# A change to a kernel

A Trainium2 kernel in Tile. Each change is traced through the code before it is run; then its result is given, and at the end why.

## The inputs

From the reference program:

~~~python
D_MODEL = 1024
BATCH = 1
SEQ = 2048
DEPTH = 1
D_INNER = 2 * D_MODEL
GLA_WIDTH = D_INNER // 2
MLSTM_WIDTH = D_INNER - GLA_WIDTH
GLA_HEADS = 4
GLA_KEY_WIDTH = GLA_WIDTH // 2
GLA_DK = GLA_KEY_WIDTH // GLA_HEADS
GLA_DV = GLA_WIDTH // GLA_HEADS
GLA_GATE_RANK = 16
GLA_GATE_TAU = 16.0
MLSTM_HEADS = 4
MLSTM_DH = MLSTM_WIDTH // MLSTM_HEADS
QKV_BLOCK = 4
QKV_NBLOCKS = MLSTM_WIDTH // QKV_BLOCK
CONV_WIDTH = 4
CHUNK = 64
EPS = 1e-6
SPLIT_SIZES = (GLA_KEY_WIDTH, GLA_KEY_WIDTH, GLA_WIDTH, GLA_WIDTH, GLA_GATE_RANK, MLSTM_WIDTH, MLSTM_WIDTH)
PROJ_WIDTH = sum(SPLIT_SIZES)
kernel_name = "hymba_style_gla_mlstm_hybrid"
_first_inputs = setup_inputs
_narrow_inputs = setup_inputs
~~~

The reference program's inputs, by name, type and shape:

~~~text
x: float32 [1, 2048, 1024]
norm_g: float32 [1024]
w_in: float32 [1024, 5136]
w_gla_gate_up: float32 [16, 512]
b_gla_gate: float32 [512]
gla_norm_g: float32 [4, 256]
conv_w: float32 [4, 1024]
conv_b: float32 [1024]
w_q_m: float32 [256, 4, 4]
w_k_m: float32 [256, 4, 4]
w_v_m: float32 [256, 4, 4]
w_igate: float32 [3072, 4]
b_igate: float32 [4]
w_fgate: float32 [3072, 4]
b_fgate: float32 [4]
mlstm_norm_g: float32 [4, 256]
mlstm_skip: float32 [1024]
w_out: float32 [2048, 1024]
final_norm_g: float32 [1024]
~~~

## The kernel

This version passes the check below. Parts that the changes do not touch are left out, as marked.

~~~python
from contextlib import ExitStack
import concourse.bass as bass
import concourse.tile as tile
from concourse import mybir
from concourse.bass import ds
from concourse.masks import make_identity
from concourse._compat import with_exitstack
from concourse.bass_isa import ReduceOp
F32 = mybir.dt.float32
I32 = mybir.dt.int32
F32R = mybir.dt.float32r
BF16 = mybir.dt.bfloat16
# ... lines 13 to 15 left out
P = 128
S = 2048
D = 1024
TB = 512
NB = S // TB
NC = TB // P
KT = D // P
# ... lines 23 to 32 left out
class Order:
    def __init__(self):
        self.t = 0.0
        self.done = set()
        self.att = []
        self.active = []
        self.free = [0.0, 0.0]
    def wait(self):
        while self.free[0] > self.t:
            yield self.free[0] - self.t
    def hold(self, drain):
        self.free = [self.free[1], self.t + drain]
    def run(self, proj, width):
        proj = [proj, 0.0, None, 0]
        while True:
            while self.att and sum(st[3] for st in self.active) + self.att[0][1] <= width:
                g, n = self.att.pop(0)
                self.active.append([g, 0.0, None, n])
            for st in self.active + [proj]:
                if st[0] is None or st[1] > self.t or (st[2] is not None and st[2] not in self.done):
                    continue
                self.step(st)
                break
            else:
                live = [st for st in self.active + [proj] if st[0] is not None]
                if not live:
                    return
                due = [st[1] for st in live if st[2] is None or st[2] in self.done]
                assert due, [st[2] for st in live]
                self.t = min(due)
            self.active = [st for st in self.active if st[0] is not None]
    def step(self, st):
        try:
            r = next(st[0])
        except StopIteration:
            st[0] = None
            return
        st[1], st[2] = self.t, None
        if isinstance(r, str):
            st[2] = r
        elif isinstance(r, tuple):
            st[1], st[2] = self.t + r[1], r[0]
        elif r:
            st[1] = self.t + r
@with_exitstack
def fast_path(ctx, tc, inside, xT, x, w_fm, w_v, w_r, wqT, wkT, wvT, wv, wg, w_up, b_g,
              norm_g, gla_g, conv_w, conv_b, b_if, ml_g, skip, w_out, fin_g, out):
    nc = tc.nc
    od = Order()
    mk = lambda es, n, bufs, **k: es.enter_context(tc.tile_pool(name=n, bufs=bufs, **k))
    dram = mk(ctx, "dram", 1, space=bass.MemoryType.DRAM)
    u_dr = dram.tile([NB, KT, 2, P, TB], F32, name="u_dr")
    o_dr = dram.tile([S // P, P, 2 * KT, P], F32, name="o_dr")
    const = mk(ctx, "const", 1)
    ctx.enter_context(tc.manual_schedule(engines={mybir.EngineType.PE}))
    ident = const.tile([P, P], F32, name="ident")
    make_identity(nc, ident)
    ones = const.tile([P, P], F32, name="ones")
    nc.vector.memset(ones, 1.0)
    tri = const.tile([P, P], F32, name="tri")
    nc.gpsimd.affine_select(out=tri, in_=ones, pattern=[[1, P]], compare_op=ALU.is_ge,
                            fill=0.0, base=0, channel_multiplier=-1)
    trib = tri.unsqueeze(1).broadcast_to([P, NC, P])
    nhalf = const.tile([P, 1], F32, name="nhalf")
    nc.vector.memset(nhalf, -0.5)
    rstd = const.tile([P, S // P], F32, name="rstd")
    f1 = const.tile([P, 1], F32, name="f1")
    f2 = const.tile([P, 1], F32, name="f2")
    def mm(o, l, r, start, stop, **k):
        n = o.free_size()
        od.t += max(n, 256) / 2400.0 if l.dtype == F32R else max(4 * n, 64) / 2400.0
        nc.tensor.matmul(o, l, r, start=start, stop=stop, **k)
    def mm3(o, l, r, start, stop):
        (lh, ll), (rh, rl) = l, r
        mm(o, lh, rh, start, False)
        mm(o, lh, rl, False, False)
        mm(o, ll, rh, False, stop)
    def tr(o, i):
        od.t += 0.107
        nc.tensor.transpose(o, i, ident)
    def after(chain):
# ... lines 114 to 119 stand in the diff
        nc.gpsimd.tensor_tensor(dst, a, nhalf.broadcast_to([P, n]), op=ALU.pow)
    def log_sig(dst, src, tmp, absin, **ab):
        nc.scalar.activation(tmp, absin, AF.Abs, **ab)
        nc.scalar.activation(tmp, tmp, AF.Exp, scale=-1.0)
        nc.scalar.activation(tmp, tmp, AF.Ln, bias=1.0)
    class Proj:
        AHEAD = 5
        def __init__(self, es, blocks):
            self.up = mk(es, "up", 1, side="right")
            self.wp = mk(es, "wp", 1, side="right")
            self.ps = mk(es, "ps_p", 2, space=PSUM, side="right")
            self.blocks = blocks
            self.ng = self.up.tile([P, KT], F32, name="ng")
            nc.sync.dma_start(self.ng, norm_g)
            self.pieces = []
            for _, _, jobs in blocks:
                for grp in jobs:
                    n = 2 if grp[0][0] == "fm" else 4
# ... lines 138 to 159 stand in the diff
                    n = 2 * nv
                    r3 = raw[:, :n].rearrange("p (k n) -> p k n", n=nv)
# ... lines 162 to 173 stand in the diff
            wo[k, j] = (hi, lo)
        def slot(self, tag, bufs):
            return self.up.tile([P, 512], F32R, name="t_" + tag, tag=tag, bufs=bufs)
        def early(self):
            xk = [self.slot("xk", 2) for i in range(2)] + [self.slot("uhs", 2) for i in range(2)]
            for i in range(2):
# ... lines 180 to 190 stand in the diff
            ss = self.up.tile([P, NC, 2], F32, name="ss", bufs=2)
            for t in range(NC):
                for q in range(2):
                    xt = self.up.tile([P, 512], F32, name="xtok", bufs=1)
                    nc.sync.dma_start(xt, x[b * NC + t, :, 512 * q:512 * q + 512])
                    nc.scalar.activation(xt, xt, AF.Square, accum_out=ss[:, t, q:q + 1])
            s1 = self.up.tile([P, NC], F32, name="s1")
            nc.vector.tensor_tensor(s1, ss[:, :, 0], ss[:, :, 1], op=ALU.add)
            rsqrt(self.up, rstd[:, b * NC:(b + 1) * NC], s1, NC, 1.0 / D, "rsa")
        def diag(self, b):
            self.dg = self.up.tile([P, NC, P], F32, name="dg")
            nc.vector.tensor_tensor(self.dg, ident.unsqueeze(1).broadcast_to([P, NC, P]),
                                    rstd[:, b * NC:(b + 1) * NC].unsqueeze(2).broadcast_to([P, NC, P]), op=ALU.mult)
        def bcast(self):
            pr = ps_t.tile([P, TB], F32, name="pr", tag="pt")
            mm(pr, ones, self.dg.rearrange("p c t -> p (c t)"), True, True)
            self.R = self.up.tile([P, TB], F32, name="R", bufs=2)
            nc.scalar.copy(self.R, pr)
        def start(self):
            self.xs = []
            for k in range(KT):
                if k % 2 == 0:
                    x2 = gp.tile([P, 2, TB], F32, name="xk0", tag="qp" if k < 6 else "zs", bufs=3)
                xk = x2[:, k % 2, :]
                nc.sync.dma_start(xk, xT[0, :, k, :])
                if k in (0, 1):
                    self.fetch(k + 1)
                self.xs.append(xk)
            for k in range(KT):
                uu = gp.tile([P, TB], F32, name="uu0", tag="th", bufs=2)
                nc.vector.tensor_scalar(uu, self.xs[k], self.ng[:, k:k + 1], None, op0=ALU.mult)
                self.usplit(k, uu)
                self.uready[k] = 0.0
        def scale0(self):
            pr = ps_t.tile([P, NC, 2], F32, name="prs", tag="pt")
            for k in range(KT):
                nc.gpsimd.tensor_tensor(self.xs[k], self.xs[k], self.xs[k], op=ALU.mult)
                for t in range(NC):
                    mm(pr[:, t, :], self.xs[k][:, t * P:(t + 1) * P], ones[:, 0:2], k == 0 and t == 0, k == KT - 1 and t == NC - 1)
            rsqrt(self.up, rstd[:, 0:NC], pr[:, :, 0], NC, 1.0 / D, "rsa")
            self.diag(0)
        def usplit(self, k, uu):
            hi = self.up.tile([P, TB], F32R, name=f"uh{k}")
            lo = self.up.tile([P, TB], F32R, name=f"ul{k}")
            nc.scalar.copy(hi, uu)
            nc.vector.tensor_tensor(lo, uu, hi.bitcast(F32), op=ALU.subtract)
            self.u[k] = (hi, lo)
        def uspill(self, b, k):
            xk = self.up.tile([P, TB], F32, name="xk", bufs=2)
# ... lines 240 to 248 stand in the diff
            hi = self.up.tile([P, TB], F32R, name=f"uh{k}")
            lo = self.up.tile([P, TB], F32R, name=f"ul{k}")
            nc.sync.dma_start(hi.bitcast(F32), u_dr[b, k, 0])
            nc.sync.dma_start(lo.bitcast(F32), u_dr[b, k, 1])
            self.u[k] = (hi, lo)
            self.uready[k] = od.t + 3.0
        def stream(self):
            self.start()
            pc = 0
            for bi, (b, new, jobs) in enumerate(self.blocks):
# ... lines 259 to 269 stand in the diff
                            yield from od.wait()
                            self.bcast()
                            od.hold(1.5)
                        if 0 <= gi - 5 < KT:
                            self.uspill(nxt[0], gi - 5)
                    for need in grp[0][2] if isinstance(grp[0][2], list) else [grp[0][2]]:
                        if need:
                            yield need
                    for j in grp:
                        if hasattr(j[3], "pre"):
                            j[3].pre(b)
                    if grp[0][0] == "fm":
                        g = len(grp)
                        pp = [self.ps.tile([P, TB], F32, name="pp", tag="pp") for j in grp]
                        for k in range(KT):
                            if first:
                                yield max(0.0, self.uready[k] - od.t)
# ... lines 287 to 293 stand in the diff
                                c = slice((k % 4) * P, (k % 4 + 1) * P)
                                mm(pp[i], hi[:, c], uh, k == 0, False)
                                mm(pp[i], hi[:, c], ul, False, False)
                                mm(pp[i], lo[:, c], uh, False, k == KT - 1)
                                yield 0
                            if last and nxt:
                                self.uload(nxt[0], k)
                            elif last:
                                self.wsplit(*self.wo[4 + k], *[self.up.tile([P, TB], F32R, name=f"u{c}{k}") for c in "hl"])
                        pc += 2 * g
# ... lines 304 to 312 stand in the diff
                        _, h, _, drain = grp[0]
                        nv = DV + 16 if h == 0 else DV
                        for t in range(NC):
                            pv = self.ps.tile([P, TB], F32, name="pv", tag="pp")
                            ts_ = slice(t * P, (t + 1) * P)
                            for k in range(KT):
# ... lines 319 to 325 stand in the diff
                                mm(pv[:, :nv], uh[:, ts_], hi[:, c], k == 0, False)
                                mm(pv[:, :nv], ul[:, ts_], hi[:, c], False, False)
                                mm(pv[:, :nv], uh[:, ts_], lo[:, c], False, k == KT - 1)
                                yield 0
                            drain(b, t, pv)
                        pc += 4
            py = [self.ps.tile([P, TB], F32, name="py", tag="pp") for j in range(2)]
            self.fetch(len(self.pieces))
            for k, j in self.wo:
                y_mm(py[j], 0, k, j, k == KT, False)
                yield 0
            py2.append(py)
    def silu2(pool, dst, src, R=None):
        if R is not None:
            z = pool.tile([P, TB], F32, name="zr", tag="th", bufs=2)
            nc.vector.tensor_tensor(z, src, R, op=ALU.mult)
            src = z
        th = pool.tile([P, TB], F32, name="th", bufs=2)
        nc.scalar.activation(th, src, AF.Tanh, scale=0.5)
        nc.vector.scalar_tensor_tensor(dst, th, 1.0, src, op0=ALU.add, op1=ALU.mult)
    def spill(b, k0, ost):
        for e in range(2):
            nc.sync.dma_start(o_dr[b * NC:(b + 1) * NC, :, k0 + e, :].rearrange("c p t -> p c t"),
                                ost[:, e, :].rearrange("p (c t) -> p c t", t=P))
    left = ctx.enter_context(ExitStack())
    right = ctx.enter_context(ExitStack())
    cst = mk(left, "cst", 1)
    gp = mk(left, "gp", 1)
    sp = mk(left, "sp", 2)
    ps_o = mk(left, "ps_o", 2, space=PSUM)
    ps_u = mk(right, "ps_u", 2, space=PSUM, side="right")
    ps_t = mk(left, "ps_t", 2, space=PSUM)
    wvs = cst.tile([P, KT, P], F32, name="wvs")
    wqk = cst.tile([P, KT, P], F32, name="wqk")
    weff = cst.tile([P, 2 * KT, 32], F32, name="weff")
    sel = cst.tile([P, 8], F32, name="sel")
    sm = {}
    for n, ap, sh in (("mlg", ml_g, [P, KT]), ("skp", skip, [P, KT]), ("cw", conv_w, [P, KT, 4]),
                      ("cb", conv_b, [P, KT]), ("bif", b_if, [P, 8])):
        sm[n] = cst.tile(sh, F32, name=n)
        nc.gpsimd.dma_start(sm[n], ap)
    mlg, skp, cw, cb, bif = (sm[n] for n in ("mlg", "skp", "cw", "cb", "bif"))
    nc.vector.tensor_scalar(mlg, mlg, 0.5, None, op0=ALU.mult)
    nc.vector.tensor_scalar(skp, skp, 0.25, None, op0=ALU.mult)
    dfl = cst.tile([P, NB, NC, H], F32, name="dfl")
    msc = cst.tile([P, NB * NC + 1, H], F32, name="msc")
    nc.vector.memset(msc[:, 0, :], 0.0)
    Tm = [cst.tile([P, 2, 258], F32, name=f"Tm{h}") for h in range(H)]
    xm, xpair, cm, zsm, gts = {}, {}, {}, {}, {}
    drains = {}
    def xm_drain(t):
        def f(b, pp):
            if t % 2 == 0:
                xpair[t // 2] = gp.tile([P, 2, TB + 4], F32, name=f"xm{t // 2}", tag=f"x{t // 2}")
            xt = xpair[t // 2][:, t % 2, :]
            if b == 0:
                nc.vector.memset(xt[:, 0:4], 0.0)
            else:
                nc.vector.tensor_copy(xt[:, 0:4], xm[t][1])
            if b == 0:
                nc.vector.tensor_tensor(xt[:, 4:], pp, pj.R0, op=ALU.mult)
            else:
                nc.scalar.copy(xt[:, 4:], pp)
            hl = sp.tile([P, 4], F32, name=f"hl{t}", bufs=1)
            if b < NB - 1:
                nc.vector.tensor_copy(hl, xt[:, TB:TB + 4])
            xm[t] = (xt, hl)
            ca = gp.tile([P, TB], F32, name="ca", tag="ca", bufs=2)
            nc.scalar.activation(ca, xt[:, 4:], AF.Identity, scale=cw[:, t, 3:4], bias=cb[:, t:t + 1])
            for j in range(3):
                nc.vector.scalar_tensor_tensor(ca, xt[:, 1 + j:1 + j + TB], cw[:, t, j:j + 1], ca, op0=ALU.mult, op1=ALU.add)
            ct = gp.tile([P, TB], F32, name=f"c{t}")
            silu2(gp, ct, ca)
            cm[t] = ct
            if t == KT - 1:
                od.done.add(f"x{b}")
        return f
    def zneed(b, h):
        return f"m{b}_{h - 3}" if h >= 3 else (f"m{b - 1}_{h + 1}" if b else None)
    def zm_drain(t):
        def f(b, pp):
            if t % 2 == 0:
                zsm[b, t // 2] = gp.tile([P, 2, TB], F32, name="zs", bufs=3)
            silu2(gp, zsm[b, t // 2][:, t % 2, :], pp, pj.R0 if b == 0 else None)
            if t % 2:
                od.done.add(f"z{b}_{t // 2}")
        return f
    m_blocks = []
    for b in range(NB):
        g = []
        need = lambda t: f"m{b - 1}_{t // 2}" if b else None
# ... lines 417 to 419 left out
    def setup():
# ... lines 421 to 426 left out
        for half in range(2):
            h0 = 4 * half
            wgs = gp.tile([P, 3, 4, 8], F32, name="wgs", tag="ctk", bufs=2)
            nc.gpsimd.dma_start(wgs, wg.rearrange("p (a t) e -> p a t e", a=3)[:, :, h0:h0 + 4, :])
            wT = {}
            for n, ap, tg, bf in (("q", wqT, "C", 2), ("k", wkT, "v1", 2), ("v", wvT, "A", 2)):
                wT[n] = gp.tile([P, 4, P], F32, name="wT" + n, tag=tg, bufs=bf)
# ... lines 434 to 449 left out
    def gates(b):
# ... lines 451 to 462 left out
        nc.scalar.copy(pgs, pg)
# ... lines 464 to 476 left out
        nc.vector.scalar_tensor_tensor(lf, f, 0.0, ab, op0=ALU.min, op1=ALU.subtract)
# ... lines 478 to 489 left out
        nc.vector.tensor_tensor(a, G[:, :, 0:4], bb[:, 0], op=ALU.subtract)
# ... lines 491 to 498 left out
        nc.vector.tensor_tensor(wk, a, M, op=ALU.subtract)
        nc.scalar.activation(wk, wk, AF.Exp)
        ga = sp.tile([P, NC, H], F32, name="ga")
        nc.vector.tensor_tensor(ga, msc[:, m0:m0 + NC], M, op=ALU.subtract)
# ... lines 503 to 508 left out
        nc.vector.tensor_tensor(dfl[:, b], M, a, op=ALU.subtract)
# ... lines 510 to 527 left out
    def mattn(b, h):
        yield f"x{b}"
        yield 4.0
        qp = gp.tile([P, 2, TB], F32, name="qp", tag="qp", bufs=3)
        ost = gp.tile([P, 2, TB], F32, name="ost", bufs=2)
        for e in range(2):
# ... lines 534 to 537 left out
            nc.scalar.copy(qp[:, e, :], pq)
# ... lines 539 to 543 left out
        for c in range(NC):
            cs = slice(c * P, (c + 1) * P)
            for e in range(2):
                mm(pa[:, cs], cm[2 * h + e][:, cs], qp[:, e, cs], e == 0, e == 1)
        A = gp.tile([P, NC, P], F32, name="A", bufs=2)
# ... lines 549 to 554 left out
        def prep_v(p):
            pv = ps_t.tile([P, 2, 2, P], F32, name="pmv", tag="pt")
            v1 = gp.tile([P, 2, 258], F32, name="v1", tag="v1", bufs=2)
# ... lines 558 to 566 left out
        def prep_c(p):
            pv = ps_t.tile([P, 2, 2, P], F32, name="pmc", tag="pt")
            ctk = gp.tile([P, 2, 2, P], F32, name="ctk", tag="ctk", bufs=2)
# ... lines 570 to 574 left out
            nc.scalar.copy(ctk, pv)
        if (b, h) != (0, 0):
            yield f"mm{b}_{h - 1}" if h else f"mm{b - 1}_{H - 1}"
# ... lines 578 to 584 left out
        on = {}
        for c in range(NC):
            cs = slice(c * P, (c + 1) * P)
            first = b == 0 and c == 0
            last = b == NB - 1 and c == NC - 1
            if not first:
                C = gp.tile([P, 2, 258], F32, name="C", tag="C", bufs=2)
                nc.scalar.activation(C, T, AF.Copy, scale=ga[:, c, h:h + 1])
            v1, ctk = kv[c]
            if not last:
                for e in range(2):
                    pu = ps_u.tile([P, 258], F32, name="pmu", tag="pu")
                    mm(pu, ctk[:, e, :], v1, True, True)
                    if first:
                        nc.scalar.copy(T[:, e, :], pu)
# ... lines 600 to 618 left out
            o = gp.tile([P, DV], F32, name="on", bufs=4)
# ... lines 620 to 628 left out
        od.done.add(f"mm{b}_{h}")
        if f"z{b}_{h}" not in od.done:
            yield f"z{b}_{h}"
# ... lines 632 to 639 left out
        od.done.add(f"m{b}_{h}")
# ... lines 641 to 660 left out
    nc.vector.tensor_tensor(upk[64:80, :], wup, upk[0:16, :].bitcast(F32), op=ALU.subtract)
    vv, zz, bc, ebs, qq, kk, rts = {}, {}, {}, {}, {}, {}, {}
    def v_drain(h):
        def f(b, t, pv):
            if t == 0:
                vv[b, h] = gp.tile([P, NC, DV], F32, name="v", tag="qp", bufs=3)
                if h == 0:
                    rts[b] = gp.tile([P, NC, 16], F32, name="rt")
            nc.scalar.copy(vv[b, h][:, t, :], pv[:, :DV])
# ... lines 670 to 674 left out
    def z_drain(h, e):
        def f(b, pp):
            if e == 0:
                zz[b, h] = gp.tile([P, 2, TB], F32, name="zs", bufs=3)
            silu2(gp, zz[b, h][:, e, :], pp)
            if e:
                od.done.add(f"za{b}_{h}")
        return f
    def q_drain(h):
        def pre(b):
            eb = gp.tile([P, TB], F32, name="eb", tag=f"c{2 + 3 * (h % 2)}")
            nc.scalar.activation(eb, bc[b, h], AF.Exp, scale=-1.0 / TAU)
            ebs[b, h] = eb
        def f(b, pp):
            qq[b, h] = gp.tile([P, TB], F32, name="qt", tag=f"c{1 + 3 * (h % 2)}")
# ... lines 690 to 692 left out
    def k_drain(h):
# ... lines 694 to 697 left out
        def f(b, pp):
            kk[b, h] = gp.tile([P, TB], F32, name="kt", tag=f"c{0 + 3 * (h % 2)}")
            nc.vector.tensor_tensor(kk[b, h], pp, bc[b, h], op=ALU.mult)
            od.done.add(f"k{b}_{h}")
# ... lines 702 to 704 left out
    for b in range(NB):
        prev = lambda h: f"a{b}_{h - 3}" if h >= 3 else (f"a{b - 1}_{h + 1}" if b else f"m{NB - 1}_{h + 1}")
        prev2 = lambda h: f"a{b}_{h - 2}" if h >= 2 else (f"a{b - 1}_{h + 2}" if b else f"m{NB - 1}_{h + 1}")
# ... lines 708 to 713 left out
    def ggates(b):
# ... lines 715 to 722 left out
        nc.vector.tensor_tensor(rstk[32:48, :], prr[0:16, :], rstk[0:16, :].bitcast(F32), op=ALU.subtract)
        od.hold(1.5)
        yield 2.0
        prs = [gp.tile([P, 2, TB + 4], F32, name=f"bc{p}", tag=f"x{p}") for p in range(2)]
# ... lines 727 to 749 left out
    def gattn(b, h):
        yield f"k{b}_{h}"
# ... lines 752 to 757 left out
        for c in range(NC):
            cs = slice(c * P, (c + 1) * P)
            mm(pa[:, cs], kt[:, cs], qt[:, cs], True, True)
            tr(pt[:, cs], kt[:, cs])
        A = gp.tile([P, NC, P], F32, name="A", bufs=2)
        nc.vector.tensor_tensor(A, pa.rearrange("p (c t) -> p c t", t=P), trib, op=ALU.mult)
        ktk = gp.tile([P, TB], F32, name="ktk", tag="ca", bufs=2)
        nc.scalar.copy(ktk, pt)
        ost = gp.tile([P, 2, TB], F32, name="ost", bufs=2)
        od.hold(1.5)
        od.hold(1.5)
        yield 1.6
        ons = {}
        for c in range(NC):
            cs = slice(c * P, (c + 1) * P)
            i = c % 2
            first = b == 0 and c == 0
            if not first:
                Sx = gp.tile([P, DV], F32, name="Sx", tag="v1", bufs=2)
                if c == 0:
                    gl = elast[h]
                else:
                    gl = eb[:, c * P - 1:c * P]
                nc.scalar.activation(Sx, T, AF.Copy, scale=gl)
            if b < NB - 1 or c < NC - 1:
                pu = ps_u.tile([P, DV], F32, name="pu", tag="pu")
                mm(pu, ktk[:, cs], v[:, c, :], True, True)
                if first:
                    nc.vector.tensor_copy(T, pu)
                else:
                    nc.vector.scalar_tensor_tensor(T, T, gl, pu, op0=ALU.mult, op1=ALU.add)
            if i == 0:
                po = ps_o.tile([P, 2, DV], F32, name="po", tag="po")
                ss = sp.tile([P, 2], F32, name="gss")
            mm(po[:, i, :], A[:, c, :], v[:, c, :], True, first)
            if not first:
                yield 0.3
                mm(po[:, i, :], qt[:, cs], Sx, False, True)
            jk = sp.tile([P, DV], BF16, name="gjk", bufs=1)
            nc.scalar.activation(jk, po[:, i, :], AF.Square, accum_out=ss[:, i:i + 1])
            if i:
                rs = sp.tile([P, 2], F32, name="grs")
                rsqrt(sp, rs, ss, 2, 1.0 / DV, "grsa")
                on = []
                for j in range(2):
                    o = gp.tile([P, DV], F32, name="on", bufs=4)
                    nc.vector.tensor_scalar(o, po[:, j, :], rs[:, j:j + 1], None, op0=ALU.mult)
                    on.append(o)
                ons[c // 2] = on
            yield 0.9
        el = sp.tile([P, 1], F32, name=f"el{h}")
        nc.vector.tensor_copy(el, eb[:, TB - 1:TB])
        elast[h] = el
        if f"za{b}_{h}" not in od.done:
            yield f"za{b}_{h}"
        zs = zz[b, h]
        yield from od.wait()
        fin_pair2(ons[0], zs, glag[:, 2 * h:2 * h + 2], 0, ost)
        od.hold(1.6)
        yield 4.0
        yield from od.wait()
        fin_pair2(ons[1], zs, glag[:, 2 * h:2 * h + 2], 2 * P, ost)
        od.hold(1.6)
        spill(b, 2 * h, ost)
        od.done.add(f"a{b}_{h}")
    elast = {}
    def fin_pair2(on, zs, g, t0, ost):
        pt = ps_t.tile([P, 2, 2, P], F32, name="pt", tag="pt")
        for c in range(2):
            for e in range(2):
                tr(pt[:, e, c, :], on[c][:, e * P:(e + 1) * P])
        for e in range(2):
            nc.vector.scalar_tensor_tensor(ost[:, e, t0:t0 + 2 * P], pt[:, e].rearrange("p c t -> p (c t)"),
                                           g[:, e:e + 1], zs[:, e, t0:t0 + 2 * P], op0=ALU.mult, op1=ALU.mult)
    g_att = []
    for b in range(NB):
        g_att.append((ggates(b), 0))
        g_att += [(gattn(b, h), 1) for h in range(H)]
    od.att = [(setup(), 0)] + m_att + g_att
    pj = Proj(right, m_blocks + g_blocks)
    wo, oo, py2 = {}, {}, []
# ... lines 839 to 852 stand in the diff
    for k, j in pj.wo:
        y_mm(py2[1][j], 1, k, j, k == KT, False)
    nc.vector.tensor_reduce(f2, dfl.rearrange("p a b c -> p (a b c)"), axis=mybir.AxisListType.X, op=ALU.max)
    nc.vector.tensor_reduce(f1, blast.rearrange("p a b c -> p (a b c)"), axis=mybir.AxisListType.X, op=ALU.max)
    nc.vector.scalar_tensor_tensor(f1, f1, 1.0 / TAU, f2, op0=ALU.mult, op1=ALU.max)
    nc.vector.tensor_reduce(f2, esum.rearrange("p a b -> p (a b)"), axis=mybir.AxisListType.X, op=ALU.max)
    nc.vector.scalar_tensor_tensor(f1, f2, ESCALE, f1, op0=ALU.mult, op1=ALU.max)
    fa = sp.tile([P, 1], F32, name="fa")
    nc.gpsimd.partition_all_reduce(fa, f1, P, ReduceOp.max)
    nc.vector.tensor_scalar(fa, fa, SPAN, None, op0=ALU.is_le)
    nc.vector.tensor_copy(inside, fa)
    left.close()
    nx = ctx.enter_context(ExitStack())
# ... lines 866 to 880 stand in the diff
    def y_out(t, py, xt):
        ss = fp.tile([P, 3], F32, name="fss")
        jk = fp.tile([P, 512], BF16, name="fjk", bufs=1)
        for j in range(2):
            cs = slice(512 * j, 512 * j + 512)
            nc.vector.tensor_tensor(xt[:, cs], py[j], xt[:, cs], op=ALU.add)
            nc.scalar.activation(jk, xt[:, cs], AF.Square, accum_out=ss[:, j:j + 1])
        nc.vector.tensor_tensor(ss[:, 2:3], ss[:, 0:1], ss[:, 1:2], op=ALU.add)
        rs = fp.tile([P, 1], F32, name="frs")
        rsqrt(fp, rs, ss[:, 2:3], 1, 1.0 / D, "frsa")
        for j in range(2):
# ... lines 892 to 910 stand in the diff
                y_mm(py[:, j], t, k, j, k == 0, k == 2 * KT - 1)
        y_out(t, [py[:, 0], py[:, 1]], xt)
@with_exitstack
def general_path(ctx, tc, xT, x, w_fm, w_v, w_r, wqT, wkT, wvT, wv, wg, w_up, b_g,
                 norm_g, gla_g, conv_w, conv_b, b_if, ml_g, skip, w_out, fin_g, out):
    nc = tc.nc
    G = 16
    mk = lambda es, n, bufs, **k: es.enter_context(tc.tile_pool(name=n, bufs=bufs, **k))
    dram = mk(ctx, "gdram", 1, space=bass.MemoryType.DRAM)
    PF = dram.tile([32, P, S], F32, name="PF")
    PV = dram.tile([S, H, DV], F32, name="PV")
    VM = dram.tile([S, H, DV], F32, name="VM")
    PA = dram.tile([H, P, S], F32, name="PA")
    PC = dram.tile([KT, P, S], F32, name="PC")
    QP = dram.tile([KT, P, S], F32, name="QP")
    MA = dram.tile([H, 3, P, S], F32, name="MA")
    OT = dram.tile([2 * KT, P, S], F32, name="OT")
    const = mk(ctx, "gconst", 1)
    def cload(ap, shape, name):
        t = const.tile(shape, F32, name=name)
        nc.sync.dma_start(t, ap)
        return t
    ones = const.tile([P, P], F32, name="gones")
    nc.vector.memset(ones, 1.0)
    nhalf = const.tile([P, 1], F32, name="gnhalf")
    nc.vector.memset(nhalf, -0.5)
    ng = cload(norm_g, [P, KT], "gng")
    glag = cload(gla_g, [P, KT], "gglag")
    mlg = cload(ml_g, [P, KT], "gmlg")
    skp = cload(skip, [P, KT], "gskp")
    cw = cload(conv_w, [P, KT, 4], "gcw")
    cb = cload(conv_b, [P, KT], "gcb")
    bg = cload(b_g, [P, H], "gbg")
    bif = cload(b_if, [P, 8], "gbif")
    wup = cload(w_up, [16, TB], "gwup")
    def rsqrt(pool, src, n, scale):
        a = pool.tile([P, n], F32, name="rsqa")
        nc.vector.tensor_scalar(a, src, scale, EPS, op0=ALU.mult, op1=ALU.add)
        r = pool.tile([P, n], F32, name="rsqr")
        nc.gpsimd.tensor_tensor(r, a, nhalf.broadcast_to([P, n]), op=ALU.pow)
        return r
    def log_sig(dst, src, tmp):
        nc.scalar.activation(tmp, src, AF.Abs)
        nc.scalar.activation(tmp, tmp, AF.Exp, scale=-1.0)
        nc.scalar.activation(tmp, tmp, AF.Ln, bias=1.0)
        nc.vector.scalar_tensor_tensor(dst, src, 0.0, tmp, op0=ALU.min, op1=ALU.subtract)
    with ExitStack() as es:
        sb = mk(es, "ga", 2)
        ps = mk(es, "gap", 2, space=PSUM)
        wrs = sb.tile([P, KT, 16], F32, name="wrs", bufs=1)
        nc.sync.dma_start(wrs, w_r)
        with tc.For_i(0, NB, 1) as b:
            pss = ps.tile([P, TB], F32, name="pss")
            us = []
            for k in range(KT):
                xk = sb.tile([P, TB], F32, name=f"gxk{k}", bufs=1)
                nc.sync.dma_start(xk, xT[ds(b, 1), :, k, :].rearrange("b p n -> (b p) n"))
                sq = sb.tile([P, TB], F32, name="gsq")
                nc.scalar.activation(sq, xk, AF.Square)
                nc.tensor.matmul(pss, ones, sq, start=k == 0, stop=k == KT - 1)
                us.append(xk)
            R = rsqrt(sb, pss, TB, 1.0 / D)
            for k in range(KT):
                nc.vector.scalar_tensor_tensor(us[k], us[k], ng[:, k:k + 1], R, op0=ALU.mult, op1=ALU.mult)
            for ct in range(32):
                w = sb.tile([P, D], F32, name="gw")
                nc.sync.dma_start(w, w_fm[ct])
                pp = ps.tile([P, TB], F32, name="gpp")
                for k in range(KT):
                    nc.tensor.matmul(pp, w[:, k * P:(k + 1) * P], us[k], start=k == 0, stop=k == KT - 1)
                o = sb.tile([P, TB], F32, name="go")
                nc.scalar.copy(o, pp)
                nc.sync.dma_start(PF[ct, :, ds(b * TB, TB)], o)
            for h in range(H):
                w = sb.tile([P, KT, DV], F32, name="gwv")
                nc.sync.dma_start(w, w_v[h])
                for t in range(NC):
                    pv = ps.tile([P, DV], F32, name="gpv", tag="gpp")
                    for k in range(KT):
                        nc.tensor.matmul(pv, us[k][:, t * P:(t + 1) * P], w[:, k, :], start=k == 0, stop=k == KT - 1)
                    o = sb.tile([P, DV], F32, name="gov")
                    nc.scalar.copy(o, pv)
# ... lines 993 to 997 left out
            nc.scalar.copy(rT, pr)
# ... lines 999 to 1007 left out
    with ExitStack() as es:
# ... lines 1009 to 1011 left out
        with ExitStack() as e2:
# ... lines 1013 to 1035 left out
            for t in range(KT):
# ... lines 1037 to 1045 left out
                for b in range(NB):
# ... lines 1047 to 1049 left out
                    nc.scalar.copy(o, pq)
# ... lines 1051 to 1056 left out
                    nc.scalar.copy(o, pv)
# ... lines 1058 to 1079 left out
        with ExitStack() as e2:
            st = mk(e2, "gst3", 1)
            for h in range(H):
# ... lines 1083 to 1089 left out
                nc.vector.tensor_tensor(ff, ff, m[:, 1:], op=ALU.subtract)
                nc.scalar.activation(ff, ff, AF.Exp)
                nc.sync.dma_start(MA[h, 0], ff)
                nc.vector.tensor_tensor(ii, ii, m[:, 1:], op=ALU.subtract)
# ... lines 1094 to 1098 left out
    with ExitStack() as es:
# ... lines 1100 to 1124 left out
        with tc.For_i(0, S, G) as t0:
            for h in range(H):
# ... lines 1127 to 1142 left out
                o = sb.tile([P, 2, G], F32, name="lo")
# ... lines 1144 to 1177 left out
    with ExitStack() as es:
# ... lines 1179 to 1184 left out
        nc.sync.dma_start(ws, w_out.rearrange("k p n -> p k n"))
        with tc.For_i(0, S // P, 1) as t:
            ot = sb.tile([P, 2 * KT, P], F32, name="eo")
            nc.sync.dma_start(ot, OT[:, :, ds(t * P, P)].rearrange("k p t -> p k t"))
# ... lines 1189 to 1191 left out
            for k in range(2 * KT):
                for j in range(2):
                    nc.tensor.matmul(py[:, j * 512:(j + 1) * 512], ot[:, k, :], ws[:, k, j * 512:(j + 1) * 512],
# ... lines 1195 to 1210 left out
def layouts(i):
# ... lines 1212 to 1245 left out
    a["w_out"] = c(np.asarray(i["w_out"]).reshape(2 * KT, P, D))
    a["fin_g"] = c(i["final_norm_g"])
    return a
def kernel(**inputs):
# ... lines 1250 to 1256 left out
    for name, a in layouts(inputs).items():
        arrays[f"in_{name}"] = a
        args.append(nc.dram_tensor(f"in_{name}", a.shape, _mybir.dt.from_np(a.dtype), kind="ExternalInput").ap())
    args.append(nc.dram_tensor("out_0", (S, D), F32, kind="ExternalOutput").ap())
# ... lines 1261 to 1264 left out
~~~

## The check

Each version is built for the chip and then run in the instruction-level simulator with its race detector on. The run must end, and the outputs must be finite and agree with the reference within bounds. A version can fail by a data race, a semaphore race, a deadlock, NaN or inf, wrong values, a read of memory that it has not written, or a refusal by the build. The simulator fills memory that was never written with NaN and refuses most reads of bytes that still belong to an earlier tile. Tile gives a tile its slot at its first write; tiles of one tag take their slots in the order in which the code first writes them, while other ready work may be reordered; a deadlock over slots is found when the kernel is built.

## Change 1, to the kernel above

~~~diff
--- before.py
+++ after.py
@@ -114,6 +114,10 @@
         for i, j in zip(chain, chain[1:]):
             tc.add_manual_dep(j.ins, i.ins.name, mybir.DependencyInfo(
                 mybir.DependencyClass.NoSync, mybir.DependencyReason.DATA), reason="table order")
+    def split(hi, lo):
+        raw = lo.bitcast(F32)
+        nc.scalar.copy(hi, raw)
+        nc.vector.tensor_tensor(lo, raw, hi.bitcast(F32), op=ALU.subtract)
     def rsqrt(pool, dst, src, n, scale, name, **k):
         a = pool.tile([P, n], F32, name=name, **k)
         nc.vector.tensor_scalar(a, src, scale, EPS, op0=ALU.mult, op1=ALU.add)
@@ -138,22 +142,19 @@
                     self.pieces += [(j, q) for q in range(n) for j in grp]
             self.wo = [(k, j) for k in range(KT, 2 * KT) for j in range(2)]
             self.pieces += [(("wo",) + self.wo[i] + (None,), None) for i in (2, 3, 12, 13, 14, 15)]
-            self.got = 0
+            self.got = self.sent = 0
             self.have = {}
             self.u = {}
             self.uready = {}
         def fetch(self, upto):
-            while self.got < min(upto, len(self.pieces)):
-                (kind, a, b_, _), q = self.pieces[self.got]
-                raw = self.wp.tile([P, 544], F32, name="wraw", bufs=2)
-                hi = self.wp.tile([P, 544], F32R, name="whi", bufs=6)
-                lo = self.wp.tile([P, 544], F32R, name="wlo", bufs=6)
+            while self.sent < min(upto+1, len(self.pieces)):
+                (kind, a, b, _), q = self.pieces[self.sent]
+                lo = self.wp.tile([P, 544], F32R, name="wlo", bufs=7)
+                raw = self.wp.tile([P, 544], F32, name="wraw", bufs=1)
+                n = 512
                 if kind == "wo":
-                    n = 512
-                    nc.sync.dma_start(raw[:, :n], w_out[a, :, 512 * b_:512 * b_ + 512])
-                    wo[a, b_] = (hi[:, :n], lo[:, :n])
+                    nc.sync.dma_start(raw[:, :n], w_out[a, :, 512 * b:512 * b + 512])
                 elif kind == "fm":
-                    n = 512
                     nc.sync.dma_start(raw[:, :n], w_fm[a, :, 512 * q:512 * q + 512])
                 else:
                     nv = DV + 16 if a == 0 else DV
@@ -162,12 +163,20 @@
                     nc.sync.dma_start(r3[:, :, :DV], w_v[a, :, 2 * q:2 * q + 2, :])
                     if a == 0:
                         nc.sync.dma_start(r3[:, :, DV:], w_r[:, 2 * q:2 * q + 2, :])
-                nc.scalar.copy(hi[:, :n], raw[:, :n])
-                nc.vector.tensor_tensor(lo[:, :n], raw[:, :n], hi[:, :n].bitcast(F32), op=ALU.subtract)
+                self.have[self.sent] = lo[:, :n]
+                self.sent += 1
+            while self.got < min(upto, len(self.pieces)):
+                (kind, a, b, _), q = self.pieces[self.got]
+                lo = self.have[self.got]
+                hi = self.wp.tile([P, 544], F32R, name="whi", bufs=5)[:, :lo.shape[1]]
+                nc.scalar.copy(hi, lo.bitcast(F32))
+                nc.vector.tensor_tensor(lo, lo.bitcast(F32), hi.bitcast(F32), op=ALU.subtract)
                 self.have[self.got] = (hi, lo)
+                if kind == "wo":
+                    wo[a, b] = (hi, lo)
                 self.got += 1
         def wsplit(self, k, j, hi, lo):
-            raw = self.wp.tile([P, 544], F32, name="wraw", bufs=2)
+            raw = self.wp.tile([P, 544], F32, name="wraw", bufs=1)
             nc.sync.dma_start(raw[:, :512], w_out[k, :, 512 * j:512 * j + 512])
             nc.scalar.copy(hi, raw[:, :512])
             nc.vector.tensor_tensor(lo, raw[:, :512], hi.bitcast(F32), op=ALU.subtract)
@@ -180,11 +189,9 @@
                 self.wsplit(*self.wo[i], xk[2 * i], xk[2 * i + 1])
             od_ = [self.slot("xtok", 1), self.slot("R", 2), self.slot("R", 2), self.slot("dg", 1)]
             for i in range(2):
-                raw = self.wp.tile([P, 544], F32, name="wraw", bufs=2)
-                nc.sync.dma_start(raw[:, :512].rearrange("p (k t) -> p k t", t=P), o_dr[0, :, KT + 4 * i:KT + 4 * i + 4, :])
                 hi, lo = od_[2 * i:2 * i + 2]
-                nc.scalar.copy(hi, raw[:, :512])
-                nc.vector.tensor_tensor(lo, raw[:, :512], hi.bitcast(F32), op=ALU.subtract)
+                nc.sync.dma_start(lo.bitcast(F32).rearrange("p (k t) -> p k t", t=P), o_dr[0, :, KT + 4 * i:KT + 4 * i + 4, :])
+                split(hi, lo)
                 for k in range(4):
                     oo[0, KT + 4 * i + k] = (hi[:, k * P:(k + 1) * P], lo[:, k * P:(k + 1) * P])
         def norm(self, b):
@@ -240,9 +247,8 @@
             nc.sync.dma_start(xk, xT[b, :, k, :])
             nc.vector.scalar_tensor_tensor(xk, xk, self.ng[:, k:k + 1], self.R, op0=ALU.mult, op1=ALU.mult)
             hi = self.up.tile([P, TB], F32R, name="uhs", bufs=2)
-            nc.scalar.copy(hi, xk)
             lo = xk.bitcast(F32R)
-            nc.vector.tensor_tensor(lo, xk, hi.bitcast(F32), op=ALU.subtract)
+            split(hi, lo)
             nc.sync.dma_start(u_dr[b, k, 0], hi.bitcast(F32))
             nc.sync.dma_start(u_dr[b, k, 1], lo.bitcast(F32))
         def uload(self, b, k):
@@ -259,11 +265,11 @@
                 nxt = self.blocks[bi + 1] if bi + 1 < len(self.blocks) else None
                 for gi, grp in enumerate(jobs):
                     first, last = gi == 0, gi == len(jobs) - 1
-                    if gi == 1 and nxt and nxt[1]:
+                    if gi == 1 and new and nxt[1]:
                         self.norm(nxt[0])
                     if gi == len(jobs) - 3 and not nxt:
                         self.early()
-                    if nxt and nxt[1]:
+                    if new:
                         if gi == 4:
                             self.diag(nxt[0])
                         elif gi == 5:
@@ -287,7 +293,7 @@
                             if first and bi == 0 and k == KT - 1:
                                 self.scale0()
                             if k % 4 == 0:
-                                self.fetch(pc + (k // 4) * g + g - 1 + self.AHEAD)
+                                self.fetch(pc + (k // 4) * g + g - 1 + 4)
                             uh, ul = self.u[k]
                             for i in range(g):
                                 hi, lo = self.have[pc + (k // 4) * g + i]
@@ -304,9 +310,6 @@
                         if first and bi == 0:
                             self.bcast()
                             self.R0 = self.R
-                            for k in range(KT):
-                                for e in range(2):
-                                    nc.sync.dma_start(u_dr[0, k, e], self.u[k][e].bitcast(F32))
                         for i, j in enumerate(grp):
                             j[3](b, pp[i])
                     else:
@@ -319,7 +322,7 @@
                                 if t == 0 and k % 2 == 0:
                                     self.fetch(pc + k // 2 + 2)
                                 if t == NC - 1 and k % 2 == 0:
-                                    self.fetch(pc + k // 2 + 1 + self.AHEAD)
+                                    self.fetch(pc + k // 2 + 1 + 4)
                                 hi, lo = self.have[pc + k // 2]
                                 c = slice((k % 2) * nv, (k % 2 + 1) * nv)
                                 uh, ul = self.u[k]
@@ -839,14 +842,12 @@
     def y_mm(py, t, k, j, start, stop):
         mm3(py, oo[t, k], wo[k, j], start, stop)
     od.run(pj.stream(), 2)
-    raws = [gp.tile([P, 4, P], F32, name="o1raw", tag=f"c{6 + i}") for i in range(2)]
     oh = gp.tile([P, KT, P], F32R, name="o1h", tag="x2")
     ol = gp.tile([P, KT, P], F32R, name="o1l", tag="x3")
     for i in range(2):
         ks = slice(4 * i, 4 * i + 4)
-        nc.sync.dma_start(raws[i], o_dr[1, :, KT + 4 * i:KT + 4 * i + 4, :])
-        nc.scalar.copy(oh[:, ks], raws[i])
-        nc.vector.tensor_tensor(ol[:, ks], raws[i], oh[:, ks].bitcast(F32), op=ALU.subtract)
+        nc.sync.dma_start(ol[:, ks].bitcast(F32), o_dr[1, :, KT + 4 * i:KT + 4 * i + 4, :])
+        split(oh[:, ks], ol[:, ks])
     for k in range(KT):
         oo[1, KT + k] = (oh[:, k, :], ol[:, k, :])
     py2.append([ps_u.tile([P, TB], F32, name="py", tag="pu") for j in range(2)])
@@ -866,15 +867,14 @@
     fp = mk(nx, "fp", 2, reuse_waits="tile")
     fw = mk(nx, "fw", 1, reuse_waits="tile")
     ps_y = mk(nx, "ps_y", 2, space=PSUM, reuse_waits="tile")
-    def o_load(t, ks):
-        ot = fp.tile([P, 2 * KT, P], F32, name="ot", bufs=1)
-        nc.sync.dma_start(ot[:, ks], o_dr[t, :, ks, :])
-        oh = fp.tile([P, 2 * KT, P], F32R, name="oh")
-        ol = fp.tile([P, 2 * KT, P], F32R, name="ol")
-        nc.scalar.copy(oh[:, ks], ot[:, ks])
-        nc.vector.tensor_tensor(ol[:, ks], ot[:, ks], oh[:, ks].bitcast(F32), op=ALU.subtract)
-        for k in range(2 * KT)[ks]:
-            oo[t, k] = (oh[:, k, :], ol[:, k, :])
+    def o_load(t, halves):
+        for i in range(halves):
+            oh = fp.tile([P, KT, P], F32R, name="oh", bufs=5)
+            ol = fp.tile([P, KT, P], F32R, name="ol", bufs=5)
+            nc.sync.dma_start(ol.bitcast(F32), o_dr[t, :, KT * i:KT * i + KT, :])
+            split(oh, ol)
+            for k in range(KT):
+                oo[t, KT * i + k] = (oh[:, k, :], ol[:, k, :])
         xt = fp.tile([P, D], F32, name="fx")
         nc.sync.dma_start(xt, x[t])
         return xt
@@ -892,19 +892,20 @@
             cs = slice(512 * j, 512 * j + 512)
             nc.vector.scalar_tensor_tensor(xt[:, cs], xt[:, cs], rs, fg[:, cs], op0=ALU.mult, op1=ALU.mult)
             nc.sync.dma_start(out[t * P:(t + 1) * P, cs], xt[:, cs])
-    xts = [o_load(t, slice(0, KT)) for t in range(2)]
+    xts = [o_load(t, 1) for t in range(2)]
     for k in range(KT):
         for j in range(2):
             pj.wsplit(k, j, *[fw.tile([P, TB], F32R, name=f"f{c}{k}_{j}") for c in "hl"])
     fg = fw.tile([P, D], F32, name="fg")
     nc.sync.dma_start(fg, fin_g.partition_broadcast(P))
+    for k in range(KT):
+        for j in range(2):
+            for t in range(2):
+                y_mm(py2[t][j], t, k, j, False, k == KT - 1)
     for t in range(2):
-        for k in range(KT):
-            for j in range(2):
-                y_mm(py2[t][j], t, k, j, False, k == KT - 1)
         y_out(t, py2[t], xts[t])
     for t in range(2, S // P):
-        xt = o_load(t, slice(0, 2 * KT))
+        xt = o_load(t, 2)
         py = ps_y.tile([P, 2, TB], F32, name="py")
         for j in range(2):
             for k in range(2 * KT):
~~~

### Trace

1. Hunks in order.
 - `split(hi, lo)` is new: ScalarE copies `lo.bitcast(F32)` into `hi`, then VectorE overwrites `lo` with the remainder in place.
 - `fetch` becomes two loops with counters `sent` and `got`. Tags: `wlo` 6 to 7 slots, `wraw` 2 to 1, `whi` 6 to 5.
 - `wsplit` uses `wraw` with one slot.
 - `early` loads straight into `lo`, then calls `split`.
 - `uspill` calls `split`.
 - `stream`: spill conditions become `new`, the lookahead becomes 4, and the block-0 stores to `u_dr` are removed.
 - The tail: `o1raw` is dropped and `ol` is loaded directly. `o_load` works by halves, with `oh` and `ol` at 5 slots.
 - The last y matmuls are interleaved over t.

2. `split` itself. The copy reads `lo`'s bytes and writes `hi`; the subtract reads `lo` and `hi` and writes `lo` at equal addresses. Tile sees RAW on `hi` and WAR on `lo` and places the waits. Both tensors are in SBUF with 4-byte elements. Every caller must have written `lo` beforehand; that is the condition to test at each site.

3. `fetch`, first call. It comes from `start`, at k = 0: `self.fetch(1)`. The first loop runs while `sent < min(2, len)`, so for pieces 0 and 1. For piece 0 it does `lo = self.wp.tile([P, 544], F32R, name="wlo", bufs=7)`, then `raw = self.wp.tile([P, 544], F32, name="wraw", bufs=1)`, `n = 512`, and, for an fm piece, `nc.sync.dma_start(raw[:, :n], w_fm[a, :, 512 * q:512 * q + 512])`. Then `self.have[self.sent] = lo[:, :n]`. The DMA's destination is the `wraw` tile. What writes `lo`?

4. Following `lo`. The second loop runs while `got < 1`: `lo = self.have[0]`, `hi = ...whi...`, `nc.scalar.copy(hi, lo.bitcast(F32))`. That is the first access of any kind to this `wlo` tile, and it is a read. The only write is the next line, `nc.vector.tensor_tensor(lo, lo.bitcast(F32), hi.bitcast(F32), ...)`, which itself reads `lo`.

5. Could a line between the hunks join `raw` to `lo`? The fm and wo branches are printed whole. The v branch has `n = 2 * nv` and `r3 = raw[:, :n].rearrange(...)`, so its DMAs also land in `raw`. No `raw = lo.bitcast(F32)` and no copy from `raw` to `lo` exists; `raw` is a separate tile under a separate tag. The old text read `raw[:, :n]` in both engine operations; both reads have gone. Every weight piece is therefore split out of a tile nobody loaded. This is certain on every schedule: piece 0 reads never-written bytes, and the tile has no slot at that point because a slot comes at the first write.

6. Lookahead counts. In fm with g = 2, k = 0: upto = pc + 5, pieces pc to pc+4, five `whi`; k = 4: upto = pc + 7, live pc+2 to pc+6, again five. In the v branch at t = 3: upto = pc + k//2 + 5, five live. `wlo` adds one sent piece, six of seven. The steady state fits.

7. End of the stream. The list holds wo pieces for `i in (2, 3, 12, 13, 14, 15)`, six of them. `self.fetch(len(self.pieces))` runs before `for k, j in self.wo: y_mm(...)`, and all six are read again by `y_mm(py2[1][j], 1, k, j, ...)`. With `whi` at five slots, does the sixth have a place? It needs the slot of an earlier wo piece, which a matmul in the py2[1] loop still reads. PE is under `manual_schedule`, so that matmul follows the stream's `y_mm` for index 15, which needs the sixth `hi`. This is a slot cycle, a second fault, located at the far end of the program.

8. `wsplit`: one `wraw` slot serialises load, copy and subtract; each call's readers finish without depending on the next call. Slower only.

9. `early`, `uspill` and the `o1` tail. `early` DMAs into `lo` before `split`; `uspill` has `xk` written by the DMA and the scaling; the tail loads `ol[:, ks].bitcast(F32)` first. In all three the write precedes the read under the same tile.

10. Removed `u_dr[0]` stores. `uload(0, k)` still reads `u_dr[0]`. With `if new:` the last mLSTM block would run `diag`, `bcast` and `uspill` for its successor, block 0, provided its flag is true. The construction of the blocks is left out. `rstd[:, 0:NC]` comes from `scale0`, so `norm` is not needed for it.

11. `o_load`: t = 0 and 1 use one half each, later tiles two, so at most five halves live means two full tiles plus one; older halves are released by finished matmuls. The interleaved matmuls accumulate in four separate PSUM tiles, each with start False and stop at k = 7, so no zero region of one touches another.

12. Weighing. Step 4 occurs at the first weight piece, on every schedule; step 7 is equally certain but concerns the last six pieces. A builder that accepted the early read until all slots were assigned would report the cycle first, which keeps a deadlock as the rival. The forecast is a failure on the read of the unwritten `wlo` tile.

Verdict before the run: it reads memory that it has not written, or goes out of bounds (chance of passing: 2 in 100).

### Result

The version deadlocked.

~~~text
DeadlockException: Deadlock detected!
Tile whi_13357 (needed by I-13358, InstTensorCopy from kernel.py::172) is waiting for a slot of tag 'whi' (without tag= or offset=, a tile's tag is its name) of pool 'wp' (bufs=5); all of that tag's slots are held by whi_13157, whi_13240, whi_13243, whi_13351, whi_13354.
Tile wraw_13529 (needed by I-13530, InstDMACopy from kernel.py::180) is waiting for a slot of tag 'wraw' (without tag= or offset=, a tile's tag is its name) of pool 'wp' (bufs=1); all of that tag's slots are held by wraw_13523.
If the tiles on a line above must be live at the same time, raise bufs= for their tag or give some of them another tag.
  line 1262, in kernel: with _tile.TileContext(nc) as tc:
~~~

## Why change 1 failed

Another version passed the same check. Against the failing version (the hunks that bear on the fault; 2 others are left out):

~~~diff
--- before.py
+++ after.py
@@ -147,10 +147,9 @@
             self.u = {}
             self.uready = {}
         def fetch(self, upto):
-            while self.sent < min(upto+1, len(self.pieces)):
+            while self.sent < min(upto, len(self.pieces)):
                 (kind, a, b, _), q = self.pieces[self.sent]
-                lo = self.wp.tile([P, 544], F32R, name="wlo", bufs=7)
-                raw = self.wp.tile([P, 544], F32, name="wraw", bufs=1)
+                raw = self.wp.tile([P, 544], F32, name="wraw", bufs=2)
                 n = 512
                 if kind == "wo":
                     nc.sync.dma_start(raw[:, :n], w_out[a, :, 512 * b:512 * b + 512])
@@ -163,23 +162,24 @@
                     nc.sync.dma_start(r3[:, :, :DV], w_v[a, :, 2 * q:2 * q + 2, :])
                     if a == 0:
                         nc.sync.dma_start(r3[:, :, DV:], w_r[:, 2 * q:2 * q + 2, :])
-                self.have[self.sent] = lo[:, :n]
+                self.have[self.sent] = raw[:, :n]
                 self.sent += 1
             while self.got < min(upto, len(self.pieces)):
                 (kind, a, b, _), q = self.pieces[self.got]
-                lo = self.have[self.got]
-                hi = self.wp.tile([P, 544], F32R, name="whi", bufs=5)[:, :lo.shape[1]]
-                nc.scalar.copy(hi, lo.bitcast(F32))
-                nc.vector.tensor_tensor(lo, lo.bitcast(F32), hi.bitcast(F32), op=ALU.subtract)
+                raw = self.have[self.got]
+                hi = self.wp.tile([P, 544], F32R, name="whi", bufs=6)[:, :raw.shape[1]]
+                lo = self.wp.tile([P, 544], F32R, name="wlo", bufs=6)[:, :raw.shape[1]]
+                nc.scalar.copy(hi, raw)
+                nc.vector.tensor_tensor(lo, raw, hi.bitcast(F32), op=ALU.subtract)
                 self.have[self.got] = (hi, lo)
                 if kind == "wo":
                     wo[a, b] = (hi, lo)
                 self.got += 1
         def wsplit(self, k, j, hi, lo):
-            raw = self.wp.tile([P, 544], F32, name="wraw", bufs=1)
-            nc.sync.dma_start(raw[:, :512], w_out[k, :, 512 * j:512 * j + 512])
-            nc.scalar.copy(hi, raw[:, :512])
-            nc.vector.tensor_tensor(lo, raw[:, :512], hi.bitcast(F32), op=ALU.subtract)
+            raw = self.wp.tile([P, 544], F32, name="wraw", bufs=2)[:, :512]
+            nc.sync.dma_start(raw, w_out[k, :, 512 * j:512 * j + 512])
+            nc.scalar.copy(hi, raw)
+            nc.vector.tensor_tensor(lo, raw, hi.bitcast(F32), op=ALU.subtract)
             wo[k, j] = (hi, lo)
         def slot(self, tag, bufs):
             return self.up.tile([P, 512], F32R, name="t_" + tag, tag=tag, bufs=bufs)
~~~

The message names `whi`: five slots, all held, and a sixth tile, whi_13357, wanted by a TensorCopy, which is `nc.scalar.copy(hi, lo.bitcast(F32))` in `fetch`. The change cut `whi` to `bufs=5`.

The piece list ends with six `wo` pieces, `for i in (2, 3, 12, 13, 14, 15)`. Each is stored in `wo[a, b]` and read by `y_mm(py[j], 0, k, j, ...)` at the end of `stream`, by `y_mm(py2[1][j], 1, k, j, ...)` afterwards, and again by `y_mm(py[:, j], t, k, j, ...)` in the last loop over t. The holders are likely the first five of these. A slot comes free only after the last loop has read it. PE keeps the written order through `tc.manual_schedule`, and ahead of that loop stands the stream's matmul for the last piece, which needs the sixth `hi`. So six tiles must be live at once in five slots.

The second line, `wraw` in `wsplit`, held by wraw_13523, is likely a consequence further down.

`whi` with `bufs=6` in the repair gives all six a slot; that cures the cycle. The kernel before the change had the same piece list and was protected by `bufs=6`. The deciding rule is in the code (slot count against lifetimes), and the message confirms it.

On a chip. The build stops while the instructions are being ordered, so no program exists and nothing reaches a chip.

The trace in hindsight. Step 7 derived the cycle correctly. Step 12 ranked it wrongly, placing the unwritten read of step 4 first because it "occurs at the first weight piece". That is program order, whereas the check builds before it simulates: "a deadlock over slots is found when the kernel is built", and step 4's read of NaN-filled memory shows only in the run. Step 5's remark that the tile "has no slot at that point" was never shown to stop the build; ordering got as far as the sixth piece.

Step 4's fault is real in the code but not run: nothing loads `lo`. The passing version does not have it, since it stores `self.have[self.sent] = raw[:, :n]` and splits from `raw`.

Step 8's "Slower only" for `wraw` is not refuted by the message: the `wsplit` load stuck behind wraw_13523 is likely held up by the `whi` cycle. Step 6's counts of five are right, but hold only while pieces die in turn. Its six for `wlo` is one too many for the code as printed, where a piece that is only sent has no write to `lo` and so no slot.

To carry over. When a change lowers a tag's `bufs`, count the tiles that stay live past the steady loop, here six weights read by a second matmul loop. When a slot cycle and an unwritten read are both certain, rank the cycle first, since the build meets it before the simulator runs.
